# A change to a kernel

A Trainium2 kernel in raw Bass. Each change is traced through the code before it is run; then its result is given, and at the end why.

## The inputs

From the reference program:

~~~python
D_MODEL = 1024
BATCH = 1
SEQ = 256
DEPTH = 2
DEC_BATCH = 8
DEC_SEQ = 1
PAST_LEN = 2048
PAGE_SIZE = 128
PLE_DIM = 256
EPS = 1e-6
ROPE_BASE = 10000.0
CONV_DIM = 512
CONV_WIDTH = 31
CONV_STATE = CONV_WIDTH - 1
RET_HEADS = 4
RET_DK = 128
RET_DV = 256
RET_CHUNK = 128
MLA_HEADS = 8
MLA_Q_LORA = 384
MLA_KV_LORA = 256
MLA_NOPE = 64
MLA_ROPE = 32
MLA_V = 64
MLA_QK = MLA_NOPE + MLA_ROPE
MLA_QBLOCK = 128
D_FF = -(-8 * D_MODEL // (3 * 256)) * 256
IN_SIZES = (2 * CONV_DIM, RET_HEADS * RET_DK, RET_HEADS * RET_DK, RET_HEADS * RET_DV, RET_HEADS * RET_DV,
            MLA_Q_LORA, MLA_KV_LORA, MLA_ROPE, 3 * D_MODEL)
IN_DIM = sum(IN_SIZES)
kernel_name = 'hybrid_conv_retention_mla_decoder_step'
~~~

The reference program's inputs, by name, type and shape:

~~~text
x_prompt: float32 [1, 256, 1024]
x_sample: float32 [8, 1, 1024]
p_prompt: float32 [2, 1, 256, 256]
p_sample: float32 [2, 8, 1, 256]
cache_ckv: float32 [2, 160, 128, 256]
cache_kpe: float32 [2, 160, 128, 32]
state_ret: float32 [2, 8, 4, 128, 256]
state_conv: float32 [2, 8, 30, 512]
page_table: int32 [8, 16]
g_mix: float32 [2, 1024]
w_in: float32 [2, 1024, 7840]
w_dw: float32 [2, 31, 512]
b_dw: float32 [2, 512]
g_cln: float32 [2, 512]
b_cln: float32 [2, 512]
w_conv_out: float32 [2, 512, 1024]
g_rgn: float32 [2, 1024]
w_ret_out: float32 [2, 1024, 1024]
g_qa: float32 [2, 384]
w_uq: float32 [2, 384, 768]
g_qn: float32 [2, 96]
g_kva: float32 [2, 256]
w_uk: float32 [2, 256, 512]
w_uv: float32 [2, 256, 512]
g_kn: float32 [2, 96]
w_mla_out: float32 [2, 512, 1024]
w_out: float32 [2, 1024, 1024]
g_ffn: float32 [2, 1024]
w_gate: float32 [2, 1024, 2816]
w_up: float32 [2, 1024, 2816]
w_down: float32 [2, 2816, 1024]
g_ple: float32 [2, 1024]
w_ple_gate: float32 [2, 1024, 1024]
w_ple_proj: float32 [2, 256, 1024]
~~~

## The kernel

This version passes the check below. Parts that the changes do not touch are left out, as marked.

~~~python
from contextlib import ExitStack
import numpy as np
import concourse.bass as bass
from concourse import mybir
F32 = mybir.dt.float32
F32R = mybir.dt.float32r
I32 = mybir.dt.int32
ALU = mybir.AluOpType
ACT = mybir.ActivationFunctionType
AX = mybir.AxisListType
ds = bass.ds
P = 128
DEPTH, D, TP, NB = 2, 1024, 256, 8
# ... lines 14 to 19 left out
HM, NOPE, ROPE, VD = 8, 64, 32, 64
QK = NOPE + ROPE
QL, KVL = 384, 256
PAST, PAGE = 2048, 128
NT = PAST // PAGE
# ... lines 25 to 54 left out
def build(nc, x_in, p_in, stream, uk_in, uv_in, ukt_in, vec_in, tab_in, cache_in, pages_in, state_in, conv_in,
          y_out, ckv_out, kpe_out, ret_prompt_out, ret_sample_out, conv_prompt_out, conv_sample_out):
    ctx = ExitStack()
    with ctx:
# ... lines 59 to 61 left out
        def at_offset(name, cols, offset, dt=F32, shape=None):
            names[name] = (offset, cols * 4)
            return nc.alloc_sbuf_tensor_at(name, [P] + (shape or [cols]), dt, offset=base + offset)
        def place(name, shape, dt=F32):
            cols = int(np.prod(shape))
            off = top[0]
            top[0] += -(-cols * 4 // 32) * 32
            return at_offset(name, cols, off, dt, list(shape))
        xT = place("xT", [KT, T])
        h_hi = place("h_hi", [KT, T], F32R)
        h_lo = place("h_lo", [KT, T], F32R)
        w_raw = [place(f"w_raw{r}", [8 * P]) for r in range(RING)]
        w_hi = [place(f"w_hi{r}", [8 * P], F32R) for r in range(RING)]
        w_lo = [place(f"w_lo{r}", [8 * P], F32R) for r in range(RING)]
        tab = place("tab", [NTAB])
        vecs = place("vecs", [DEPTH, NVEC])
        vec = place("vec", [NVEC])
        pages = place("pages", [NB * NT], I32)
# ... lines 80 to 87 stand in the diff
        et = place("et", [4, T])
        rstd = place("rstd", [T])
        rsb = place("rsb", [2, T])
        kpe_own = place("kpe_own", [T])
        ckv_own = place("ckv_own", [2, NB])
        own = place("own", [HM, NB])
        qt_hi = place("qt_hi", [NB, 2, HM], F32R)
        qt_lo = place("qt_lo", [NB, 2, HM], F32R)
# ... lines 96 to 103 stand in the diff
        off_g = top[0]
        gate = place("gate", [KT, T])
        off_s = top[0]
        s_hi = place("s_hi", [KT, T], F32R)
        s_lo = place("s_lo", [KT, T], F32R)
        off_u = top[0]
        a_hi = at_offset("a_hi", FT * T, off_g, F32R, [FT, T])
        a_lo = at_offset("a_lo", FT * T, off_g + FT * T * 4, F32R, [FT, T])
        p_raw = at_offset("p_raw", 2 * T, -(-(off_g + 2 * FT * T * 4) // 32) * 32, F32, [2, T])
# ... lines 113 to 134 left out
        KV = KVL + ROPE
        cache = [at_offset(f"cache{i}", NT * KV, (off_u, off_u + NT * KV * 4, off_g)[i], F32, [NT, KV]) for i in range(3)]
        o = off_u + 2 * NT * KV * 4
        vm = at_offset("vm", 2 * 512, o, F32, [2, 512])
        sq = [at_offset(f"sq{i}", 512, names["et"][0] + 2048 * i, F32, [HM, 64]) for i in range(2)]
        o += 4096
        ssq = [at_offset(f"ssq{i}", NT * HM, o + 512 * i, F32, [NT, HM]) for i in range(3)]
        sspe = [at_offset(f"sspe{i}", NT, o + 1536 + 64 * i, F32, [NT]) for i in range(3)]
# ... lines 143 to 151 stand in the diff
        qa_lo = at_offset("qa_lo", 3 * T, off_s + 3 * T * 4, F32R, [3, T])
        ckvT = at_offset("ckvT", 2 * T, off_s + 6 * T * 4, F32, [2, T])
        km = at_offset("km", HM * T, off_s + 8 * T * 4, F32, [HM, T])
        ap_s = [at_offset(f"ap_s{i}", 384, off_ukh + 1536 * i, F32, [384]) for i in range(2)]
        ap_t = [at_offset(f"ap_t{i}", 384, off_ukh + 3072 + 1536 * i, F32, [384]) for i in range(2)]
        oM = at_offset("oM", 4 * T, names["zt"][0], F32, [4, T])
        ct_hi = [at_offset(f"ct_hi{i}", 512, off_ukt + 4096 * i, F32R, [4, P]) for i in range(2)]
        ct_lo = [at_offset(f"ct_lo{i}", 512, off_ukt + 4096 * i + 2048, F32R, [4, P]) for i in range(2)]
        cv_hi, cv_lo = s_hi, s_lo
        a_end = off_g + 2 * FT * T * 4
        total = max(end1, end2, a_end)
        assert base + total <= nc.sbuf_usable_end, (base, total, end1, end2, a_end, nc.sbuf_usable_end)
        ctx.enter_context(nc.sbuf_tensor("arena", [P, (base + total - nc.sbuf_base) // 4 + 1], F32))
        bank = [ctx.enter_context(nc.psum_tensor(f"bank{i}", [P, 512], F32)) for i in range(8)]
        DMA = 16
        class Sem:
            def __init__(self, name, per=1, credit=0):
                self.s = ctx.enter_context(nc.semaphore(name))
                self.per, self.credit = per, credit
            def at(self, l, n):
                return l * self.per + (n + self.credit)
# ... lines 173 to 175 left out
        class Steps:
            def __init__(self):
                self.n = 0
            def one(self):
                self.n += 1
                return 1
# ... lines 182 to 185 left out
        ident = tb("ident", P)
        ones = tb("ones", P)
# ... lines 188 to 283 left out
        uk_high = Sem("uk_high")
        uk_low = Sem("uk_low")
        ck_loaded = [Sem(f"ck_loaded{i}", 16 * NT * ((NB - i + 2) // 3)) for i in range(3)]
        c_kst = Sem("c_kst", NB)
        c_kt = Sem("c_kt", NB)
        c_ktc = Sem("c_ktc", NB)
        c_ksq = Sem("c_ksq", NB)
        c_kss = Sem("c_kss", NB)
        c_q = Sem("c_q", NB)
        q_pe_zeroed = Sem("q_pe_zeroed")
        c_tr = Sem("c_tr", NB * 8)
        c_hi = Sem("c_hi", NB * 8)
        c_lo = Sem("c_lo", NB * 8)
# ... lines 297 to 303 stand in the diff
        t_mx = Sem("t_mx", NB)
        t_mt = Sem("t_mt", NB)
        t_dg = Sem("t_dg", NB)
        t_bc = Sem("t_bc", NB)
        t_shift = Sem("t_shift", NB)
        t_p = Sem("t_p", NB)
        t_l = Sem("t_l", NB)
        t_lat = Sem("t_lat", NB)
# ... lines 312 to 320 left out
        ffn_high = Sem("ffn_high", FT)
        ffn_low = Sem("ffn_low", FT)
        p_high = Sem("p_high")
        p_low = Sem("p_low")
        x_final = Sem("x_final")
        act_step = Sem("act_step")
        dve_step = Sem("dve_step")
# ... lines 328 to 334 stand in the diff
        CUT_P = B0["ffn_in"] // RING * RING + RING
        @block.sync
        def _(sp):
            sp.dma_start(tab[:, :], tab_in).then_inc(tables_loaded.s, DMA)
            sp.dma_start(xT[:, :, :], x_in).then_inc(tables_loaded.s, DMA)
            sp.dma_start(vecs[:, :, :], vec_in).then_inc(tables_loaded.s, DMA)
            sp.dma_start(pages[0:1, :], pages_in).then_inc(tables_loaded.s, DMA)
            sp.wait_ge(tables_loaded.s, 4 * DMA)
            with sp.Fori(0, DEPTH) as l:
# ... lines 344 to 361 left out
                sp.dma_start(uk[:, :, :], uk_in[ds(l, 1)].rearrange("o p c n -> (o p) c n")).then_inc(mla_w_loaded.s, DMA)
# ... lines 363 to 403 left out
                for b in range(3, NB):
                    sp.wait_ge(t_lat.s, t_lat.at(l, b - 2))
# ... lines 406 to 421 left out
        def _(pool):
# ... lines 423 to 434 left out
        def _(pe):
            mm = pe.matmul
            pe.wait_ge(tables_loaded.s, 4 * DMA)
            rot = tb("rot", QK, 0, slice(0, QK))
            def three(out, w, rhs, first, last):
                a = mm(out, w[0], rhs[0], start=first, stop=False)
                mm(out, w[0], rhs[1], start=False, stop=False)
                return a, mm(out, w[1], rhs[0], start=False, stop=last)
            with pe.Fori(0, DEPTH) as l:
                def chunk(c, c_static, run, rhs, M=P, wait_k=None):
                    pe.wait_ge(chunk_free.s, chunk_free.at(l, c - 3))
                    out = bank[c_static % 4][0:M, 0:T]
                    for k, (n, n_static, a) in enumerate(run):
# ... lines 448 to 450 left out
                        if wait_k is not None:
# ... lines 452 to 468 left out
                def token_sums(w):
                    for k in range(KT):
                        pe.wait_ge(x_sq.s, x_sq.at(l, w * KT + k + 1))
                        mm(bank[4][:, 0:T], ones, (et if k < 4 else zt)[:, k % 4, :], start=k == 0, stop=k == KT - 1).then_inc(x_sum.s, 1)
# ... lines 473 to 588 left out
                mm(bank[6][0:QK, 0:T], rot, zt[0:QK, 1, :], start=True, stop=True).then_inc(kr_rot.s, 1)
                def head_sum(k, buf_bank):
# ... lines 591 to 593 left out
                    mm(buf_bank[0:QK, 0:T], ones[0:QK, 0:QK], et[0:QK, k % 4, :], start=True, stop=True).then_inc(hn_sum.s, 1)
# ... lines 595 to 597 left out
                for step in range(HM + 3):
# ... lines 599 to 603 left out
                    if 0 <= hd < HM:
# ... lines 605 to 607 left out
                        mm(bank[4 + hd % 2][0:QK, 0:T], rot, qm[0:QK, hd, :], start=True, stop=True).then_inc(uq_rot.s, 1)
# ... lines 609 to 631 left out
                mm(bank[6][:, 0:HM * NB], ones[0:QK, :], et[0:QK, 0, 0:HM * NB], start=True, stop=True).then_inc(own_sum.s, 1)
# ... lines 633 to 640 left out
                def att_scores(hd):
# ... lines 642 to 645 left out
                    mm(b[:, P:3 * P], qm[0:QK, hd, P:TP], km[0:QK, hd, 0:TP], start=True, stop=True).then_inc(at_s.s, 1)
# ... lines 647 to 652 left out
                for hd in range(HM):
# ... lines 654 to 666 left out
                    mm(bank[7][r, P:TP], vm[:, 1, hd * VD:hd * VD + VD], ap_t[hd % 2][:, TP:TP + P], start=False, stop=True)\
                        .then_inc(at_o.s, 1)
                def front(b, i, tail, turn):
                    ck = ck_loaded[i]
                    pe.wait_ge(ck.s, ck.at(l, (turn + 1) * (DMA * NT)))
                    pe.wait_ge(c_kst.s, c_kst.at(l, b + 1))
                    if tail is not None:
                        pe.wait_ge(c_lo.s, c_lo.at(l, b * 8))
                    for g in range(4):
                        ins = pe.transpose(bank[5][:, g * P:g * P + P], kpe_n[:, 4 * g:4 * g + 4, :].rearrange("p t r -> p (t r)"), ident)
                    ins.then_inc(c_kt.s, 1)
                    def turn_pair(tp):
                        if tp == 1:
                            pe.wait_ge(c_ktc.s, c_ktc.at(l, b + 1))
                        elif tp >= 2:
                            pe.wait_ge(c_lo.s, c_lo.at(l, b * 8 + (tp - 1)))
                        for u in range(2):
                            for c in range(2):
                                q = 2 * u + c
# ... lines 686 to 733 stand in the diff
                pe.wait_ge(uk_low.s, uk_low.at(l, 1))
                front(0, 0, None, 0)
                with pe.Fori(0, 2) as j:
# ... lines 737 to 743 stand in the diff
                    r = slice(hd % 2 * VD, hd % 2 * VD + VD)
                    o = hd // 2 * NB
                    for c in range(2):
                        ins = mm(bank[4][r, o:o + NB], uv[:, c, hd * VD:hd * VD + VD], lat[:, c, hd, :], start=c == 0, stop=c == 1)
                ins.then_inc(uvs_ready.s, 1)
                with pe.Fori(0, 2) as i:
                    group("gate_c", i, h)
# ... lines 751 to 767 left out
        def _(act):
            A = act.activation
            def copy(out, in_, **kw):
                return A(out, in_, ACT.Copy, **kw)
# ... lines 772 to 777 left out
            def sigmoid(out, tmp, z):
                A(tmp, z, ACT.Exp, scale=-1.0).then_inc(act_step.s, asteps.one())
                act.wait_ge(act_step.s, asteps.n)
                A(tmp, tmp, ACT.Ln, bias=1.0).then_inc(act_step.s, asteps.one())
                act.wait_ge(act_step.s, asteps.n)
                return A(out, tmp, ACT.Exp, scale=-1.0)
            def rsqrt_mean(out, total, width):
                A(out, total, ACT.Ln, scale=1.0 / width, bias=EPS).then_inc(act_step.s, asteps.one())
# ... lines 786 to 791 left out
            with act.Fori(0, DEPTH) as l:
                def cut(j, n_static):
# ... lines 794 to 798 left out
                    copy(w_hi[r][:, :], w_raw[r][:, :]).then_inc(w_high.s, 1)
                def split_x(w, gain, there):
                    for k in range(KT):
                        there(k)
                        copy(h_hi[:, k, :], xT[:, k, :], scale=col(gain, k)).then_inc(h_high.s, 1)
                        A((et if k < 4 else zt)[:, k % 4, :], xT[:, k, :], ACT.Square).then_inc(x_sq.s, 1)
# ... lines 805 to 816 left out
                copy(u_smp[:, :, :, 0:30], conv_stage[:, :, :, :]).then_inc(conv_state_placed.s, 1)
# ... lines 818 to 827 left out
                copy(conv_new[:, :, :, :], u_smp[:, :, :, 1:31]).then_inc(conv_new_ready.s, 1)
# ... lines 829 to 838 left out
                copy(k_smp[0:NB, :], bank[6][0:NB, :]).then_inc(k_copied.s, 1)
                with act.Fori(0, 2) as i:
# ... lines 841 to 845 left out
                    copy(v_smp[0:NB, ds(i * 512, 512)], bank[6][0:NB, :]).then_inc(v_copied.s, 1)
# ... lines 847 to 856 left out
                A(et[:, :, :], yconv[:, :, :], ACT.Square).then_inc(cln_sq.s, 1)
                act.wait_ge(cln_sum.s, cln_sum.at(l, 2))
                rsqrt_mean(rsb[:, 0, :], bank[5][:, 0:T], CONV).then_inc(cln_root.s, 1)
# ... lines 860 to 862 left out
                copy(cv_hi[:, 0:CT, :], yconv[:, :, :]).then_inc(conv_high.s, 1)
                act.wait_ge(conv_stored.s, conv_stored.at(l, 32))
                for hd in range(HR):
                    act.wait_ge(ret_o.s, ret_o.at(l, hd + 1))
                    copy(oT[:, 2 * hd:2 * hd + 2, 0:TP], bank[6][:, :].rearrange("p (e t) -> p e t", e=2)).then_inc(ret_oc.s, 1)
                    act.wait_ge(ret_st.s, ret_st.at(l, hd + 1))
                    copy(ret_stage[:, hd, :], bank[7][:, 0:DV]).then_inc(ret_stc.s, 1)
# ... lines 870 to 873 left out
                def gn_square(hd):
# ... lines 875 to 878 left out
                    A(et[:, e:e + 2, :], oT[:, 2 * hd:2 * hd + 2, :], ACT.Square).then_inc(gn_sq.s, 1)
                def gn_rt(hd):
# ... lines 881 to 883 left out
                    rsqrt_mean(rsb[:, hd % 2, :], bank[4 + hd][:, 0:T], DV).then_inc(gn_root.s, 1)
                def gn_hi(hd):
                    act.wait_ge(gn_y.s, gn_y.at(l, hd + 1))
                    copy(s_hi[:, 2 * hd:2 * hd + 2, :], oT[:, 2 * hd:2 * hd + 2, :]).then_inc(gn_high.s, 1)
# ... lines 888 to 915 left out
                for n, width in enumerate((QL, KVL)):
                    act.wait_ge(kvq_sum.s, kvq_sum.at(l, n + 1))
                    rsqrt_mean(rsb[:, n, :], bank[4 + n][:, 0:T], width).then_inc(kvq_root.s, 1)
                def head_square(k, buf):
                    if k >= 4:
                        act.wait_ge(hn_done.s, hn_done.at(l, k - 3))
                    A(et[0:QK, k % 4, :], buf, ACT.Square).then_inc(hn_sq.s, 1)
# ... lines 923 to 936 left out
                for step in range(HM + 2):
                    if step < HM:
                        copy(km[NOPE:QK, step, :], kpe_own[NOPE:QK, :])
                        act.wait_ge(kn_ready.s, kn_ready.at(l, step + 1))
                        copy(km[0:NOPE, step, :], bank[4 + step % 2][0:NOPE, 0:T]).then_inc(kn_copied.s, 1)
# ... lines 942 to 950 left out
                copy(own[:, :, :].rearrange("p b h -> p (b h)"), bank[6][:, 0:HM * NB]).then_inc(own_copied.s, 1)
                act.wait_ge(qt_ready.s, qt_ready.at(l, 1))
                for c in range(2):
                    ins = copy(qt_hi[:, :, c, :], bank[7][:, c * 64:c * 64 + 64].rearrange("p (h b) -> p b h", h=HM))
                ins.then_inc(qt_high.s, 1)
                def att_exp(hd):
                    i = hd % 2
                    act.wait_ge(at_m.s, at_m.at(l, hd + 1))
                    A(ap_s[i][:, 0:P], ap_s[i][:, 0:P], ACT.Exp, scale=ATT_SCALE, bias=small[:, 4 + 2 * i:5 + 2 * i],
                      accum_out=small[:, 8 + 2 * i:9 + 2 * i])
                    A(ap_s[i][:, P:3 * P], ap_s[i][:, P:3 * P], ACT.Exp, scale=ATT_SCALE, bias=small[:, 5 + 2 * i:6 + 2 * i],
                      accum_out=small[:, 9 + 2 * i:10 + 2 * i]).then_inc(at_p.s, 1)
                att_exp(0)
                for hd in range(HM):
                    if hd + 1 < HM:
                        att_exp(hd + 1)
                    act.wait_ge(at_t.s, at_t.at(l, hd + 1))
                    copy(ap_t[hd % 2][:, :], bank[6][:, 0:3 * P]).then_inc(at_tc.s, 1)
                    act.wait_ge(at_o.s, at_o.at(l, hd + 1))
# ... lines 970 to 991 stand in the diff
                    copy(kpeT[:, :, :], bank[5][:, :].rearrange("p (g k) -> p g k", g=4)).then_inc(c_ktc.s, 1)
                    def high(tp):
                        act.wait_ge(c_tr.s, c_tr.at(l, b * 8 + (tp + 1)))
                        copy(ct_hi[tp % 2][:, :, :], bank[4 + tp % 2][:, :].rearrange("p (q k) -> p q k", q=4)).then_inc(c_hi.s, 1)
                    high(0)
                    for tp in range(NT // 2):
                        if tp + 1 < NT // 2:
                            high(tp + 1)
                        for u in range(2):
                            t = 2 * tp + u
                            act.wait_ge(c_kn.s, c_kn.at(l, b * NT + (t + 1)))
                            if t == 0:
# ... lines 1004 to 1025 stand in the diff
                    for u in range(3):
                        front(j * 3 + (u + 1), (u + 1) % 3, j * 3 + u, j + (u + 2) // 3)
                    asteps_restart()
# ... lines 1029 to 1034 stand in the diff
                copy(s_hi[:, 4:8, :], oM[:, :, :]).then_inc(mla_high.s, 1)
                asteps_restart()
                with act.Fori(0, 2) as i:
                    exps("gate_c", i, range(4))
                    asteps_restart()
                for k in range(KT):
                    if k % 2 == 0:
                        cut(0, B0["mla_out"] + k // 2 + 3)
                    act.wait_ge(mix_done.s, mix_done.at(l, k + 1 if k < 4 else KT))
                    copy(s_hi[:, k, :], mix[:, k, :]).then_inc(mix_high.s, 1)
# ... lines 1045 to 1049 left out
                with act.Fori(0, 2 * FT // 4) as i:
                    exps("ffn_in", i, (0,))
                    for u in range(2):
                        cut(i, B0["ffn_in"] + 2 * u + 1 + 3)
                        act.wait_ge(ffn_a.s, ffn_a.at(l, i * 2 + (u + 1)))
                        copy(a_hi[:, ds(i * 2 + u, 1), :].rearrange("p o t -> p (o t)"), zt[:, 2 * u, :]).then_inc(ffn_high.s, 1)
# ... lines 1056 to 1064 left out
                copy(p_hi[:, :, :], p_raw[:, :, :]).then_inc(p_high.s, 1)
# ... lines 1066 to 1073 left out
        def _(v):
# ... lines 1075 to 1080 left out
            tt, stt = v.tensor_tensor, v.scalar_tensor_tensor
# ... lines 1082 to 1088 left out
            with v.Fori(0, DEPTH) as l:
# ... lines 1090 to 1095 left out
                def take(stage, i, r, out=None, rows=P, rs=rstd[:, :], s=None):
# ... lines 1097 to 1099 left out
                    tt(out, bank[c % 4][0:rows, 0:T], rs[0:rows, :], ALU.mult).then_inc(chunk_free.s, 1)
# ... lines 1101 to 1104 left out
                def taps(ct, i, r):
                    for j in range(4):
                        w = 4 * r + j
                        stt(yconv[:, ct, 0:TP], u_ext[:, ct, ds(i * 16 + w, TP)],
                               vec[:, ds(i * 16 + (VEC["w_dw"] + ct * 32 + w), 1)], yconv[:, ct, 0:TP], ALU.mult, ALU.add).then_inc(dve_step.s, steps.one())
# ... lines 1110 to 1118 left out
                def gated_sum(stage, done=None, first=False):
                    with v.Fori(0, 2) as i:
                        for r in range(4):
# ... lines 1122 to 1134 left out
                            else:
                                ins.then_inc(dve_step.s, steps.one())
                        steps_restart()
                def add_to_x(stage):
                    with v.Fori(0, 2) as i:
                        for r in range(4):
# ... lines 1141 to 1143 left out
                            tt(x, bank[c % 4][:, 0:T], x, ALU.add).then_inc(chunk_free.s, 1)
# ... lines 1145 to 1147 left out
                v.memset(u_ext[:, :, 0:30], 0.0).then_inc(dve_step.s, steps.one())
                v.memset(u_ext[:, :, 30 + TP:288], 0.0).then_inc(dve_step.s, steps.one())
                steps_restart()
                with v.Fori(0, 2) as i:
                    for r in range(4):
                        take("glu", i, r)
                        if r % 2:
# ... lines 1155 to 1157 left out
                            tt(flat(u_ext[:, ds(m, 1), 30:30 + TP]), zt[:, r - 1, 0:TP], et[:, r, 0:TP], ALU.mult).then_inc(dve_step.s, steps.one())
                            tt(u_smp[:, ds(m, 1), :, 30:31].rearrange("p o b w -> p (o b w)"), zt[:, r - 1, TP:T], et[:, r, TP:T], ALU.mult).then_inc(dve_step.s, steps.one())
# ... lines 1160 to 1166 left out
                v.tensor_reduce(small[:, 0:CT * NB], conv_prod[:, :, :, :].rearrange("p c b w -> p (c b) w"), AX.X, ALU.add).then_inc(dve_step.s, steps.one())
                v.wait_ge(dve_step.s, steps.n)
                steps_restart()
                with v.Fori(0, 2) as i:
                    for r in range(4):
# ... lines 1172 to 1176 left out
                        tt(et[:, r, :], zt[:, r, :], cos, ALU.mult).then_inc(dve_step.s, steps.one())
                        tt(qk[lo, ds(i * 4 + r, 1), :].rearrange("p o t -> p (o t)"), zt[hi, r, :], tab[hi, ds(i * T + TAB["rope_s"], T)], ALU.mult).then_inc(dve_step.s, steps.one())
                        tt(qk[hi, ds(i * 4 + r, 1), :].rearrange("p o t -> p (o t)"), zt[lo, r, :], tab[lo, ds(i * T + TAB["rope_s"], T)], ALU.mult).then_inc(dve_step.s, steps.one())
# ... lines 1180 to 1196 left out
                with v.Fori(0, 2) as i:
                    for r in range(5):
                        if r < 4:
                            take("rg", i, r)
                        if r:
                            q = r - 1
                            sigmoid_there(i * 4 + (E0["rg"] + q))
                            tt(flat(rgs[:, ds(i * 4 + q, 1), :]), zt[:, q, :], et[:, q, :], ALU.mult).then_inc(dve_step.s, steps.one())
# ... lines 1205 to 1208 left out
                tt(ys, ys, small[:, 0:CT * NB].rearrange("p (c b) -> p c b", c=CT), ALU.add).then_inc(conv_done.s, 1)
# ... lines 1210 to 1214 left out
                for c in range(CT):
                    stt(yconv[:, c, :], yconv[:, c, :], col("g_cln", c), rsb[:, 0, :], ALU.mult, ALU.mult).then_inc(dve_step.s, steps.one())
# ... lines 1217 to 1223 left out
                tt(cv_lo[:, 0:CT, :], yconv[:, :, :], cv_hi[:, 0:CT, :].bitcast(F32), ALU.subtract).then_inc(conv_split.s, 1)
# ... lines 1225 to 1231 left out
                        v.tensor_scalar(k_mask[i][0:NB, :], k_smp[0:NB, :], tab[0:NB, ds(b + TAB["ident"], 1)], None, ALU.mult)\
# ... lines 1233 to 1243 left out
                for hd in range(HR):
                    v.wait_ge(gn_sum.s, gn_sum.at(l, hd + 1))
                    o = oT[:, 2 * hd:2 * hd + 2, :]
                    stt(o, bank[4 + hd][:, 0:T].unsqueeze(1).broadcast_to([P, 2, T]), -1.0 / DV, o, ALU.mult, ALU.add).then_inc(gn_c.s, 1)
                for hd in range(HR):
# ... lines 1249 to 1251 left out
                    tt(o, o, r.unsqueeze(1).broadcast_to([P, 2, T]), ALU.mult).then_inc(dve_step.s, steps.one())
# ... lines 1253 to 1257 left out
                    tt(s_lo[:, 2 * hd:2 * hd + 2, :], o, s_hi[:, 2 * hd:2 * hd + 2, :].bitcast(F32), ALU.subtract).then_inc(gn_low.s, 1)
# ... lines 1259 to 1284 left out
                tt(kpe_own[pe_rows, :], bank[6][pe_rows, 0:T], m_sin, ALU.mult).then_inc(dve_step.s, steps.one())
                tt(zt[pe_rows, 1, :], zt[pe_rows, 1, :], m_cos, ALU.mult).then_inc(dve_step.s, steps.one())
                v.wait_ge(dve_step.s, steps.n)
                tt(kpe_own[pe_rows, :], kpe_own[pe_rows, :], zt[pe_rows, 1, :], ALU.add).then_inc(kpe_ready.s, 1)
                def head_norm(k, buf, gain):
                    v.wait_ge(hn_root.s, hn_root.at(l, k + 1))
                    r = et[0:QK, k % 4, :]
                    stt(buf, buf, col(gain)[0:QK, :], r, ALU.mult, ALU.mult).then_inc(hn_done.s, 1)
                for step in range(HM + 4):
                    if step < HM:
                        c = C0["uq"] + step
                        v.wait_ge(chunk_ready.s, chunk_ready.at(l, c + 1))
                        tt(qm[0:QK, step, :], bank[c % 4][0:QK, 0:T], rsb[0:QK, 0, :], ALU.mult).then_inc(chunk_free.s, 1)
                    hd = step - 1
                    if 0 <= hd < HM:
                        v.wait_ge(uq_rot.s, uq_rot.at(l, hd + 1))
                        q = qm[pe_rows, hd, :]
                        tt(zt[pe_rows, hd % 4, :], bank[4 + hd % 2][pe_rows, 0:T], m_sin, ALU.mult).then_inc(dve_step.s, steps.one())
                        tt(q, q, m_cos, ALU.mult).then_inc(dve_step.s, steps.one())
                        v.wait_ge(dve_step.s, steps.n)
                        tt(q, q, zt[pe_rows, hd % 4, :], ALU.add).then_inc(q_roped.s, 1)
# ... lines 1306 to 1316 left out
                for q in range(4):
                    v.tensor_copy(qpe4[32 * q:32 * q + 32, :, :], et[pe_rows, 1, 0:64].rearrange("p (h b) -> p b h", h=HM)).then_inc(dve_step.s, steps.one())
                v.tensor_copy(ckv_own[:, :, :], ckvT[:, :, TP:T]).then_inc(dve_step.s, steps.one())
# ... lines 1320 to 1325 left out
                def att_max(hd):
                    i = hd % 2
                    v.wait_ge(at_s.s, at_s.at(l, hd + 1))
                    tt(ap_s[i][:, :], bank[4 + i][:, 0:384], tb("mask", 384), ALU.add).then_inc(dve_step.s, steps.one())
                    v.wait_ge(dve_step.s, steps.n)
                    v.tensor_reduce(small[:, 0:1], ap_s[i][:, 0:P], AX.X, ALU.max).then_inc(dve_step.s, steps.one())
                    v.tensor_reduce(small[:, 1:2], ap_s[i][:, P:3 * P], AX.X, ALU.max).then_inc(dve_step.s, steps.one())
                    v.wait_ge(dve_step.s, steps.n)
                    v.tensor_scalar(small[:, 4 + 2 * i:6 + 2 * i], small[:, 0:2], -ATT_SCALE, None, ALU.mult).then_inc(at_m.s, 1)
                def att_div(hd):
                    i = hd % 2
                    v.wait_ge(at_p.s, at_p.at(l, hd + 1))
                    v.reciprocal(small[:, 8 + 2 * i:10 + 2 * i], small[:, 8 + 2 * i:10 + 2 * i]).then_inc(dve_step.s, steps.one())
                    v.wait_ge(dve_step.s, steps.n)
                    v.tensor_scalar(ap_s[i][:, 0:P], ap_s[i][:, 0:P], small[:, 8 + 2 * i:9 + 2 * i], None, ALU.mult)
                    v.tensor_scalar(ap_s[i][:, P:3 * P], ap_s[i][:, P:3 * P], small[:, 9 + 2 * i:10 + 2 * i], None, ALU.mult)\
                        .then_inc(at_n.s, 1)
                att_max(0)
                for hd in range(HM):
                    if hd + 1 < HM:
# ... lines 1346 to 1352 stand in the diff
                    def low(tp):
                        v.wait_ge(c_hi.s, c_hi.at(l, b * 8 + (tp + 1)))
                        tt(ct_lo[tp % 2][:, :, :], bank[4 + tp % 2][:, :].rearrange("p (q k) -> p q k", q=4),
                           ct_hi[tp % 2][:, :, :].bitcast(F32), ALU.subtract).then_inc(c_lo.s, 1)
                    low(0)
                    for tp in range(NT // 2):
                        if tp + 1 < NT // 2:
# ... lines 1360 to 1365 stand in the diff
                            tail_step(tail, (0, 1, 3, 5, 6, 7).index(tp))
                def tail_step(tail, step):
                    b, i = tail
                    if step == 0:
                        v.wait_ge(c_ss.s, c_ss.at(l, b * NT + NT))
                        v.wait_ge(c_kss.s, c_kss.at(l, b + 1))
                        tt(kn_r[:, :, :], ssq[i][:, :, :], sspe[i][:, :].unsqueeze(2).broadcast_to([P, NT, HM]), ALU.add)\
# ... lines 1373 to 1392 stand in the diff
                    elif step == 4:
# ... lines 1394 to 1406 stand in the diff
                            ins = tt(lat[:, c, :, ds(b, 1)].rearrange("p h o -> p (h o)"), small[:, 64 + 8 * c:72 + 8 * c], small[:, 56:64], ALU.mult)
                        ins.then_inc(t_fin.s, 1)
                steps_restart()
                front(0, 0, None)
                steps_restart()
                with v.Fori(0, 2) as j:
                    for u in range(3):
                        front(j * 3 + (u + 1), (u + 1) % 3, (j * 3 + u, u))
                    steps_restart()
                front(NB - 1, 1, (NB - 2, 0))
                for step in range(6):
                    tail_step((NB - 1, 1), step)
                v.wait_ge(mla_high.s, mla_high.at(l, 1))
                tt(s_lo[:, 4:8, :], oM[:, :, :], s_hi[:, 4:8, :].bitcast(F32), ALU.subtract).then_inc(mla_split.s, 1)
# ... lines 1421 to 1425 left out
                for k in range(KT):
                    v.wait_ge(mix_high.s, mix_high.at(l, k + 1))
                    tt(s_lo[:, k, :], mix[:, k, :], s_hi[:, k, :].bitcast(F32), ALU.subtract).then_inc(mix_low.s, 1)
# ... lines 1429 to 1432 left out
                with v.Fori(0, 2 * FT // 4) as i:
# ... lines 1434 to 1437 left out
                    for u in range(2):
# ... lines 1439 to 1444 left out
                        tt(zt[:, g, :], zt[:, g, :], et[:, g, :], ALU.mult).then_inc(dve_step.s, steps.one())
# ... lines 1446 to 1453 left out
                tt(p_lo[:, :, :], p_raw[:, :, :], p_hi[:, :, :].bitcast(F32), ALU.subtract).then_inc(p_low.s, 1)
                gates("ple_gate")
                with v.Fori(0, 2) as i:
                    for r in range(4):
# ... lines 1458 to 1463 left out
                        tt(x, x, zt[:, r, :], ALU.add).then_inc(dve_step.s, steps.one())
                    steps_restart()
            v.sem_inc(x_final.s, 1)
def constants():
# ... lines 1468 to 1474 left out
    def put(name, a, rows=slice(0, P), off=0):
# ... lines 1476 to 1496 left out
    half = ROPE // 2
# ... lines 1498 to 1502 left out
def kernel(x_prompt, x_sample, p_prompt, p_sample, cache_ckv, cache_kpe, state_ret, state_conv, page_table,
# ... lines 1504 to 1507 left out
    A = np.asarray
# ... lines 1509 to 1517 left out
    def layer_stream(l):
# ... lines 1519 to 1521 left out
        glu_a, glu_g, rq, rk, rv, rg, q_a, kv_a, _, ga, gb, gc = part
# ... lines 1523 to 1540 left out
    def vectors(l):
        def cols(g, n):
# ... lines 1543 to 1584 left out
~~~

## The check

Each version is built for the chip and then run in the instruction-level simulator with its race detector on. The run must end, and the outputs must be finite and agree with the reference within bounds. A version can fail by a data race, a semaphore race, a deadlock, NaN or inf, wrong values, a read of memory that it has not written, or a refusal by the build. The simulator fills memory that was never written with NaN and refuses most reads of bytes that still belong to an earlier tile.

## Change 1, to the kernel above

~~~diff
--- before.py
+++ after.py
@@ -80,8 +80,10 @@
         uk = place("uk", [2, 512])
         uv = place("uv", [2, 512])
         off_ukh = top[0]
-        uk_hi = place("uk_hi", [2, 512], F32R)
-        uk_lo = place("uk_lo", [2, 512], F32R)
+        UKW = 512 + HM
+        UKA, UKB = slice(0, 256 + HM), slice(256 + HM, UKW)
+        uk_hi = place("uk_hi", [2, UKW], F32R)
+        uk_lo = place("uk_lo", [2, UKW], F32R)
         off_ukt = top[0]
         uk_t = place("uk_t", [HM, 256])
         zt = place("zt", [4, T])
@@ -96,8 +98,6 @@
         qpe4 = place("qpe4", [NB, HM])
         lat = place("lat", [2, HM, NB])
         small = place("small", [96])
-        q_hi = [place(f"q_hi{i}", [2, HM], F32R) for i in range(3)]
-        q_lo = [place(f"q_lo{i}", [2, HM], F32R) for i in range(3)]
         q_pe = [place(f"q_pe{i}", [4, HM]) for i in range(3)]
         off_mix = top[0]
         mix = place("mix", [KT, T])
@@ -143,9 +143,12 @@
         kn_r = at_offset("kn_r", NT * HM, o + 1728, F32, [NT, HM])
         sc = at_offset("sc", NT * HM, o + 2240, F32, [NT, HM])
         pr = at_offset("pr", NT * HM, o + 2752, F32, [NT, HM])
+        scores = [at_offset(f"scores{i}", NT * HM, o + 3264 + 512 * i, F32, [NT, HM]) for i in range(3)]
+        scores_pe = [at_offset(f"scores_pe{i}", NT * HM, off_g + NT * KV * 4 + 512 * i, F32, [NT, HM]) for i in range(3)]
+        latn = at_offset("latn", KVL, names["rsb"][0])
         kpeT = at_offset("kpeT", 512, o - 4096, F32, [4, P])
         kpe_n = at_offset("kpe_n", 512, o - 2048, F32, [NT, ROPE])
-        end2 = o + 3264
+        end2 = o + 4800
         qm = at_offset("qm", HM * T, off_g, F32, [HM, T])
         sqg = at_offset("sqg", 5 * T, off_g, F32, [5, T])
         qa_hi = at_offset("qa_hi", 3 * T, off_s, F32R, [3, T])
@@ -297,7 +300,11 @@
         c_kn = Sem("c_kn", NB * NT)
         c_sq = Sem("c_sq", NB * NT)
         c_ss = Sem("c_ss", NB * NT)
-        c_sc = Sem("c_sc", NB)
+        c_sr = Sem("c_sr", NB * NT)
+        c_pe = Sem("c_pe", NB)
+        c_pec = Sem("c_pec", NB)
+        t_cp = Sem("t_cp", NB)
+        t_tr = Sem("t_tr", NB)
         t_tot = Sem("t_tot", NB)
         t_root = Sem("t_root", NB)
         t_s = Sem("t_s", NB)
@@ -328,7 +335,6 @@
         y_stored = Sem("y_stored", 16)
         GATES = ("gate_a", "gate_b", "gate_c", "ple_gate")
         GATE_OF = {"conv_out": "gate_a", "ret_out": "gate_b", "mla_out": "gate_c"}
-        SCORES = (6, 7, 3)
         block = ctx.enter_context(nc.Block())
         CUT_RET = (B0["conv_out"] + RING) // RING * RING
         CUT_CACHE = (B0["gate_c"] + RING) // RING * RING
@@ -686,48 +692,48 @@
                                 ins = pe.transpose(bank[4 + tp % 2][:, q * P:q * P + P], cache[i][:, 2 * tp + u, c * P:c * P + P], ident)
                         ins.then_inc(c_tr.s, 1)
                     turn_pair(0)
+                    turn_pair(1)
+                    for g in range(4):
+                        ins = mm(bank[6][:, i * P + g * 32:i * P + g * 32 + 32], kpeT[:, g, :], q_pe[i][:, :, :].rearrange("p r h -> p (r h)"),
+                                 start=True, stop=True)
+                    ins.then_inc(c_pe.s, 1)
                     pe.wait_ge(c_q.s, c_q.at(l, b + 1))
                     for tp in range(NT // 2):
-                        if tp + 1 < NT // 2:
+                        if 0 < tp < NT // 2 - 1:
                             turn_pair(tp + 1)
                         pe.wait_ge(c_lo.s, c_lo.at(l, b * 8 + (tp + 1)))
-                        if tp == 0:
-                            pe.wait_ge(c_ktc.s, c_ktc.at(l, b + 1))
                         for u in range(2):
                             t = 2 * tp + u
-                            o = bank[SCORES[i]][:, t * HM:t * HM + HM]
-                            for c in range(2):
-                                q = 2 * u + c
-                                three(o, (ct_hi[tp % 2][:, q, :], ct_lo[tp % 2][:, q, :]), (q_hi[i][:, c, :], q_lo[i][:, c, :]), c == 0, False)
-                            ins = mm(o, kpeT[:, t // 4, :], q_pe[i][:, t % 4, :], start=False, stop=True)
-                            if t == NT - 1:
-                                ins.then_inc(c_sc.s, 1)
                             if tail is not None or t >= 2:
                                 pe.wait_ge(c_sq.s, c_sq.at(l, b * NT + (t - 1)))
-                            for c in range(2):
-                                q = 2 * u + c
-                                _, ins = three(bank[u][:, :], (ct_hi[tp % 2][:, q, :], ct_lo[tp % 2][:, q, :]),
-                                               (uk_hi[:, c, :], uk_lo[:, c, :]), c == 0, c == 1)
+                                pe.wait_ge(c_sr.s, c_sr.at(l, b * NT + (t - 1)))
+                            for half, cols in enumerate((UKA, UKB)):
+                                for c in range(2):
+                                    q = 2 * u + c
+                                    _, ins = three(bank[2 * u + half][:, 0:cols.stop - cols.start], (ct_hi[tp % 2][:, q, :], ct_lo[tp % 2][:, q, :]),
+                                                   (uk_hi[:, c, cols], uk_lo[:, c, cols]), c == 0, c == 1)
                             ins.then_inc(c_kn.s, 1)
-                        if tail is not None and tp in (2, 4, 7):
-                            tail_step(tail, (2, 4, 7).index(tp))
+                        if tail is not None and tp in (2, 4, 6, 7):
+                            tail_step(tail, (2, 4, 6, 7).index(tp))
                 def tail_step(tail, step):
                     b, i = tail[0], tail[1]
                     if step == 0:
                         pe.wait_ge(t_mx.s, t_mx.at(l, b + 1))
-                        pe.transpose(bank[2][0:HM, 0:P], small[:, 0:8], ident).then_inc(t_mt.s, 1)
+                        pe.transpose(bank[7][0:HM, KVL:KVL + P], small[:, 0:8], ident).then_inc(t_mt.s, 1)
                     elif step == 1:
                         pe.wait_ge(t_dg.s, t_dg.at(l, b + 1))
-                        mm(bank[2][:, P:P + HM], ones[0:HM, :], small[0:HM, 16:24], start=True, stop=True).then_inc(t_bc.s, 1)
+                        mm(bank[7][:, 392:392 + HM], ones[0:HM, :], small[0:HM, 16:24], start=True, stop=True).then_inc(t_bc.s, 1)
+                    elif step == 2:
+                        pe.wait_ge(t_p.s, t_p.at(l, b + 1))
+                        for t in range(NT):
+                            mm(bank[7][0:HM, 0:KVL], pr[:, t, :], cache[i][:, t, 0:KVL], start=t == 0, stop=t == NT - 1)
+                        pe.wait_ge(t_l.s, t_l.at(l, b + 1))
+                        mm(bank[7][:, 400:400 + HM], ones, small[:, 48:56], start=True, stop=True).then_inc(t_lat.s, 1)
                     else:
-                        pe.wait_ge(t_p.s, t_p.at(l, b + 1))
-                        pe.wait_ge(t_l.s, t_l.at(l, b + 1))
-                        mm(bank[2][:, P + 8:P + 16], ones, small[:, 48:56], start=True, stop=True)
+                        pe.wait_ge(t_cp.s, t_cp.at(l, b + 1))
                         for c in range(2):
-                            for t in range(NT):
-                                ins = mm(bank[2][:, P + 16 + c * HM:P + 24 + c * HM], cache[i][:, t, c * P:c * P + P], pr[:, t, :],
-                                         start=t == 0, stop=t == NT - 1)
-                        ins.then_inc(t_lat.s, 1)
+                            ins = mm(bank[7][:, 408 + c * HM:416 + c * HM], latn[0:HM, c * P:c * P + P], ident[0:HM, 0:HM], start=True, stop=True)
+                        ins.then_inc(t_tr.s, 1)
                 pe.wait_ge(chunk_free.s, chunk_free.at(l, C0["gate_c"]))
                 pe.wait_ge(at_tc.s, at_tc.at(l, HM))
                 pe.wait_ge(at_oc.s, at_oc.at(l, HM))
@@ -737,7 +743,7 @@
                     for u in range(3):
                         front(j * 3 + (u + 1), (u + 1) % 3, (j * 3 + u, u), j + (u + 1) // 3)
                 front(NB - 1, 1, (NB - 2, 0), 2)
-                for step in range(3):
+                for step in range(4):
                     tail_step((NB - 1, 1), step)
                 pe.wait_ge(t_fin.s, t_fin.at(l, NB))
                 for hd in range(HM):
@@ -970,22 +976,21 @@
                     r = slice(hd % 2 * VD, hd % 2 * VD + VD)
                     copy(oM[r, hd // 2, 0:TP], bank[7][r, 0:TP]).then_inc(at_oc.s, 1)
                 act.wait_ge(own_stored.s, own_stored.at(l, 32))
-                copy(uk_hi[:, :, :], uk[:, :, :]).then_inc(uk_high.s, 1)
+                copy(uk_hi[:, :, 0:256], uk[:, :, 0:256])
+                copy(uk_hi[:, :, UKB], uk[:, :, 256:512]).then_inc(uk_high.s, 1)
                 def gather_rope(b, i, turn):
                     ck = ck_loaded[i]
                     act.wait_ge(ck.s, ck.at(l, (turn + 1) * (DMA * NT)))
                     if not isinstance(b, int) or b:
                         act.wait_ge(c_ksq.s, c_ksq.at(l, b))
-                    copy(kpe_n[:, :, :], cache[i][:, :, KVL:KV]).then_inc(c_kst.s, 1)
-                def front(b, i, tail, follows):
-                    copy(q_hi[i][:, :, :], qt_hi[:, ds(b, 1)].rearrange("p o c h -> p (o c) h").bitcast(F32))
-                    copy(q_lo[i][:, :, :], qt_lo[:, ds(b, 1)].rearrange("p o c h -> p (o c) h").bitcast(F32))
                     for r in range(4):
                         rows = slice(r * ROPE, r * ROPE + ROPE)
-                        ins = copy(q_pe[i][rows, r, :], qpe4[rows, ds(b, 1), :].rearrange("p o h -> p (o h)"))
-                    ins.then_inc(c_q.s, 1)
-                    if tail is not None:
-                        act.wait_ge(c_ss.s, c_ss.at(l, b * NT))
+                        copy(q_pe[i][rows, r, :], qpe4[rows, ds(b, 1), :].rearrange("p o h -> p (o h)"))
+                    copy(kpe_n[:, :, :], cache[i][:, :, KVL:KV]).then_inc(c_kst.s, 1)
+                def next_q(b):
+                    copy(uk_hi[:, :, 256:256 + HM], qt_hi[:, ds(b, 1)].rearrange("p o c h -> p (o c) h").bitcast(F32))
+                    copy(uk_lo[:, :, 256:256 + HM], qt_lo[:, ds(b, 1)].rearrange("p o c h -> p (o c) h").bitcast(F32)).then_inc(c_q.s, 1)
+                def front(b, i, tail, follows):
                     act.wait_ge(c_kst.s, c_kst.at(l, b + 1))
                     A(sq[0][:, :, :].rearrange("p h n -> p (h n)"), kpe_n[:, :, :].rearrange("p t r -> p (t r)"), ACT.Square).then_inc(c_ksq.s, 1)
                     act.wait_ge(c_kt.s, c_kt.at(l, b + 1))
@@ -1004,22 +1009,33 @@
                                 act.wait_ge(c_kss.s, c_kss.at(l, b + 1))
                             elif t >= 2 or tail is not None:
                                 act.wait_ge(c_ss.s, c_ss.at(l, b * NT + (t - 1)))
-                            A(sq[u][:, :, :], bank[u][:, :].rearrange("p (h n) -> p h n", h=HM), ACT.Square).then_inc(c_sq.s, 1)
+                            if t == NT - 1 and follows is not None:
+                                next_q(b + 1)
+                            for half in range(2):
+                                ins = A(sq[u][:, 4 * half:4 * half + 4, :], bank[2 * u + half][:, 0:256].rearrange("p (h n) -> p h n", h=4), ACT.Square)
+                            ins.then_inc(c_sq.s, 1)
+                            copy(scores[i][:, t, :], bank[2 * u][:, 256:256 + HM]).then_inc(c_sr.s, 1)
                         if tp == 4 and follows is not None:
                             gather_rope(b + 1, (i + 1) % 3, follows)
                         if tail is not None and tp == 0:
                             tail_root(tail)
                         if tail is not None and tp == 5:
                             tail_exp(tail)
+                        if tail is not None and tp == 6:
+                            tail_copy(tail)
                 def tail_root(b):
                     act.wait_ge(t_tot.s, t_tot.at(l, b + 1))
                     rsqrt_mean(kn_r[:, :, :], kn_r[:, :, :], QK).then_inc(t_root.s, 1)
+                def tail_copy(b):
+                    act.wait_ge(t_lat.s, t_lat.at(l, b + 1))
+                    copy(latn[0:HM, :], bank[7][0:HM, 0:KVL]).then_inc(t_cp.s, 1)
                 def tail_exp(b):
                     act.wait_ge(t_shift.s, t_shift.at(l, b + 1))
                     A(pr[:, :, :], sc[:, :, :], ACT.Exp, scale=ATT_SCALE)
                     A(small[:, 40:48], small[:, 32:40], ACT.Exp, scale=ATT_SCALE).then_inc(t_p.s, 1)
                 act.wait_ge(qt_low.s, qt_low.at(l, 1))
                 gather_rope(0, 0, 0)
+                next_q(0)
                 front(0, 0, None, 0)
                 asteps_restart()
                 with act.Fori(0, 2) as j:
@@ -1029,6 +1045,7 @@
                 front(NB - 1, 1, NB - 2, None)
                 tail_root(NB - 1)
                 tail_exp(NB - 1)
+                tail_copy(NB - 1)
                 act.wait_ge(uvs_ready.s, uvs_ready.at(l, 1))
                 copy(oM[:, :, TP:T], bank[4][:, 0:4 * NB].rearrange("p (q b) -> p q b", q=4)).then_inc(uvs_copied.s, 1)
                 act.wait_ge(uvs_copied.s, uvs_copied.at(l, 1))
@@ -1346,7 +1363,8 @@
                         att_max(hd + 1)
                     att_div(hd)
                 v.wait_ge(uk_high.s, uk_high.at(l, 1))
-                tt(uk_lo[:, :, :], uk[:, :, :], uk_hi[:, :, :].bitcast(F32), ALU.subtract).then_inc(uk_low.s, 1)
+                tt(uk_lo[:, :, 0:256], uk[:, :, 0:256], uk_hi[:, :, 0:256].bitcast(F32), ALU.subtract)
+                tt(uk_lo[:, :, UKB], uk[:, :, 256:512], uk_hi[:, :, UKB].bitcast(F32), ALU.subtract).then_inc(uk_low.s, 1)
                 def front(b, i, tail):
                     v.wait_ge(c_ksq.s, c_ksq.at(l, b + 1))
                     v.tensor_reduce(sspe[i][:, :], sq[0][:, :, :].rearrange("p h (a r) -> p (h a) r", r=ROPE), AX.X, ALU.add).then_inc(c_kss.s, 1)
@@ -1360,6 +1378,9 @@
                             low(tp + 1)
                         for u in range(2):
                             t = 2 * tp + u
+                            if t == 0:
+                                v.wait_ge(c_pe.s, c_pe.at(l, b + 1))
+                                v.tensor_copy(scores_pe[i][:, :, :].rearrange("p t h -> p (t h)"), bank[6][:, i * P:i * P + P]).then_inc(c_pec.s, 1)
                             v.wait_ge(c_sq.s, c_sq.at(l, b * NT + (t + 1)))
                             v.tensor_reduce(ssq[i][:, t, :], sq[u][:, :, :], AX.X, ALU.add).then_inc(c_ss.s, 1)
                         if tail is not None and tp in (0, 1, 3, 5, 6, 7):
@@ -1373,20 +1394,23 @@
                             .then_inc(t_tot.s, 1)
                     elif step == 1:
                         v.wait_ge(t_root.s, t_root.at(l, b + 1))
-                        v.wait_ge(c_sc.s, c_sc.at(l, b + 1))
-                        tt(sc[:, :, :], bank[SCORES[i]][:, 0:NT * HM].rearrange("p (t h) -> p t h", t=NT), kn_r[:, :, :], ALU.mult).then_inc(dve_step.s, steps.one())
+                        v.wait_ge(c_sr.s, c_sr.at(l, b * NT + NT))
+                        v.wait_ge(c_pec.s, c_pec.at(l, b + 1))
+                        tt(scores[i][:, :, :], scores[i][:, :, :], scores_pe[i][:, :, :], ALU.add).then_inc(dve_step.s, steps.one())
+                        v.wait_ge(dve_step.s, steps.n)
+                        tt(sc[:, :, :], scores[i][:, :, :], kn_r[:, :, :], ALU.mult).then_inc(dve_step.s, steps.one())
                         v.wait_ge(dve_step.s, steps.n)
                         v.tensor_reduce(small[:, 0:8], sc[:, :, :].rearrange("p t h -> p h t"), AX.X, ALU.max).then_inc(t_mx.s, 1)
                     elif step == 2:
                         v.wait_ge(t_mt.s, t_mt.at(l, b + 1))
-                        v.tensor_reduce(small[0:HM, 8:9], bank[2][0:HM, 0:P], AX.X, ALU.max).then_inc(dve_step.s, steps.one())
+                        v.tensor_reduce(small[0:HM, 8:9], bank[7][0:HM, KVL:KVL + P], AX.X, ALU.max).then_inc(dve_step.s, steps.one())
                         v.wait_ge(dve_step.s, steps.n)
                         v.tensor_scalar(small[0:HM, 16:24], ident[0:HM, 0:HM], small[0:HM, 8:9], None, ALU.mult).then_inc(t_dg.s, 1)
                     elif step == 3:
                         v.wait_ge(t_bc.s, t_bc.at(l, b + 1))
                         o = flat(own[:, ds(b, 1), :])
                         m = small[:, 24:32]
-                        tt(m, bank[2][:, P:P + HM], o, ALU.max).then_inc(dve_step.s, steps.one())
+                        tt(m, bank[7][:, 392:392 + HM], o, ALU.max).then_inc(dve_step.s, steps.one())
                         v.wait_ge(dve_step.s, steps.n)
                         tt(sc[:, :, :], sc[:, :, :], m.unsqueeze(1).broadcast_to([P, NT, HM]), ALU.subtract).then_inc(dve_step.s, steps.one())
                         tt(small[:, 32:40], o, m, ALU.subtract).then_inc(t_shift.s, 1)
@@ -1394,13 +1418,13 @@
                         v.wait_ge(t_p.s, t_p.at(l, b + 1))
                         v.tensor_reduce(small[:, 48:56], pr[:, :, :].rearrange("p t h -> p h t"), AX.X, ALU.add).then_inc(t_l.s, 1)
                     else:
-                        v.wait_ge(t_lat.s, t_lat.at(l, b + 1))
-                        tt(small[:, 56:64], bank[2][:, P + 8:P + 16], small[:, 40:48], ALU.add).then_inc(dve_step.s, steps.one())
+                        v.wait_ge(t_tr.s, t_tr.at(l, b + 1))
+                        tt(small[:, 56:64], bank[7][:, 400:400 + HM], small[:, 40:48], ALU.add).then_inc(dve_step.s, steps.one())
                         v.wait_ge(dve_step.s, steps.n)
                         v.reciprocal(small[:, 56:64], small[:, 56:64]).then_inc(dve_step.s, steps.one())
                         v.wait_ge(dve_step.s, steps.n)
                         for c in range(2):
-                            stt(small[:, 64 + 8 * c:72 + 8 * c], small[:, 40:48], ckv_own[:, c, ds(b, 1)], bank[2][:, P + 16 + c * HM:P + 24 + c * HM],
+                            stt(small[:, 64 + 8 * c:72 + 8 * c], small[:, 40:48], ckv_own[:, c, ds(b, 1)], bank[7][:, 408 + c * HM:416 + c * HM],
                                       ALU.mult, ALU.add).then_inc(dve_step.s, steps.one())
                         v.wait_ge(dve_step.s, steps.n)
                         for c in range(2):
~~~

### Trace

1. The hunks, in order.
 - Layout: `uk_hi` and `uk_lo` widen to `[2, 520]`, with `UKA` = 0:264 and `UKB` = 264:520. `q_hi` and `q_lo` go.
 - Offsets: new `scores[3]`, `scores_pe[3]` (behind `cache[2]`) and `latn` (over `rsb`). `end2` rises by 1536.
 - Semaphores: `c_sc` goes. `c_sr`, `c_pe`, `c_pec`, `t_cp`, `t_tr` arrive, and `SCORES` is dropped.
 - PE: rope scores go to bank 6, `three` writes banks 0 to 3 in halves, the tail moves to bank 7 and has four steps.
 - ACT: `uk_hi` is split in two copies; `q_pe` copies move into `gather_rope`; `next_q` is new; the head of `front` loses the q copies and a `c_ss` wait; squares go by halves, and a copy to `scores` and `tail_copy` are added.
 - DVE: `uk_lo` in two pieces, `scores_pe` copy, tail reads from `scores` and bank 7.

2. Widened weights. Columns 0:256 hold heads 0-3, 256:264 the query, 264:520 heads 4-7. Does every column have a writer before PE reads it? `uk_low` covers the DVE columns, and `next_q(0)` fills 256:264 of both buffers before `pe.wait_ge(c_q.s, ...)` passes. `c_q` gets 1 + 7 = 8 increments for `NB` = 8, since `follows` is None only for the last batch. `next_q(b + 1)` overwrites at t = 15 after ACT waited `c_kn` = b*16+16, so PE has finished with batch b. The aliases `ap_s` and `ap_t` end at 6144 bytes and their last readers precede `at_o`, which ACT awaited. Closed.

3. Rope scores. `kpeT[:, g, :]` has partition (t%4)*32+r, and `q_pe` is block diagonal, so output column r*8+h of group g is tile 4g+r. Flat that is t*8+h, matching `scores_pe`. Bank 6 columns i*128..i*128+127 stay under 384. Could PE write bank 6 for b+1 while DVE reads it for b? DVE issues its copy at t = 0, before `low(2)`, and PE's next front awaits `c_lo` = (b+1)*8. The Trainium skill's PSUM page calls the VectorE queue strict FIFO, so the copy is behind that count. `q_pe[i]` is filled before the `kpe_n` copy that raises `c_kst`, which PE awaits. Closed.

4. Main products. For u = 0 banks 0 and 1, for u = 1 banks 2 and 3. Each is one accumulation group of 264 or 256 columns in its own bank, `start` at c = 0. Under 512 fp32, so it fits one bank. At t = 2 PE awaits `c_sq` = 1 and `c_sr` = 1 of the batch, which cover the squares of both halves and the score copy of t = 0. At t = 0 of a later batch, count b*16-1 covers t = 14 of the batch before. At t = 0 of batch 0, `chunk_free` for the chunks before `gate_c` frees the four banks. Transposes: `turn_pair(0)`, `(1)` up front, then 2..7 for tp 1..6; eight in all. Closed.

5. Tail. PE steps fall at tp 2, 4, 6, 7. Can ACT's `tail_copy` at tp 6 block PE's step 2? Step 2 needs `t_p` (ACT, tp 5) and `t_l` (DVE step 4, tp 6, after `c_sq` of t = 13, which ACT raised before `tail_copy`). ACT then gets `t_lat`; PE step 3 at tp 7 gets `t_cp`; DVE step 5 gets `t_tr`. No cycle. In bank 7 the latent sum is 0:256, the maxima 256:384, then 392, 400, 408..423: disjoint, and no second group opens within the latent group. `latn[0:HM, cP:cP+P]` times an 8x8 identity gives [128, 8]. Cache slots are released at `t_lat`, after step 2 read them. Closed.

6. Score storage. `scores_pe` sits at `off_g` + 18432..19967, inside the range of `km` and `s_lo`. `km` is last read by the prompt attention, which PE ends before the `c_pe` increment DVE waits on. `s_lo[:, 4:8]` starts at `off_g` + 16896 + 4224 = 21120, above it. `scores[i]` is reused after three batches, by which time the tail has consumed it. Closed.

7. Removed block in ACT's `front`. The old head, before the rope square, held
 `if tail is not None: act.wait_ge(c_ss.s, c_ss.at(l, b * NT))`.
 The new head is only `act.wait_ge(c_kst.s, c_kst.at(l, b + 1))` followed by `A(sq[0][:, :, :]..., kpe_n..., ACT.Square)`. What did the removed wait guard? `sq[0]`, which DVE reads with `v.tensor_reduce(ssq[i][:, t, :], sq[u][:, :, :], ...)` for every even t. Is that read still ordered before the overwrite?

8. Batch 0 into batch 1, by hand.
 - t = 14 (u = 0): ACT waits `c_ss` = 13, writes `sq[0]`, raises `c_sq` to 15.
 - DVE, on `c_sq` = 15, reads `sq[0]` and will raise `c_ss` to 15.
 - t = 15 (u = 1): ACT waits `c_ss` = 14, which covers reads of t = 0..13 only, writes `sq[1]`, copies scores.
 - `front(1, ...)`: ACT waits `c_kst` = 2, raised by ACT itself in `gather_rope` at tp 4, and writes `sq[0]`.
 No wait for `c_ss` = 15 stands between.

9. Does another path order it? `c_kn` = 16 comes from PE, whose t = 15 waits are `c_sq` = 14, `c_sr` = 14 and `c_lo` = 8. `low(7)` is issued by DVE at tp 6, before its t = 14 reduce, so `c_lo` = 8 says nothing of that read. The tail waits of ACT lie at tp 0, 5 and 6, before t = 14. The `c_kss` wait at t = 0 and the `c_ss` wait at t = 1 of batch 1 come after the rope square has been issued. The body of `asteps_restart` is left out, but none is called between the fronts of u = 0, 1, 2, so batch 1 to 2 has the same gap whatever it does. The DVE read and the ACT write of `sq[0]` are unordered.

10. Remaining places. `kpe_n` is guarded by `c_ksq` and, as regards PE, by `c_kn` of the batch. The space sum depends on unprinted totals; growth is about 1.3 KiB net and cannot be formed.

11. Weighing. Counts, layouts and the new tail hold together. The dropped `c_ss` wait leaves a write-after-read on `sq[0]` between ScalarE and VectorE at each batch boundary, on every schedule without an ordering edge. Values could be right when DVE happens to be quick, but a race detector on ordering should report it. The forecast is a data race, met first at a front after batch 0.

Verdict before the run: it fails with a data race (chance of passing: 6 in 100).

### Result

The version failed with a data race.

~~~text
RaceCondition: Single-core race (core 0)
WRITE(sq0_121) without proper synchronization with prior op READ(sq0_121) which is DVE instruction #505, but this WRITE is only synchronized with DVE instructions through #504.
Prior Instruction I-12419 : DVE TensorReduce wait:S[c_sq]>=R[DVE_tmp_12416] out=[dt.float32@ssq0_123_set+112:[[128, 128], [1, 8]]] in=[dt.float32@sq0_121_set:[[512, 128], [64, 8], [1, 64]]] op=AluOpType.add axis=AxisListType.X  update:S[c_ss]++1
Current Instruction I-8583 : ACT Activation wait:S[c_kst]>=R[Activation_tmp_8580] out=[dt.float32@sq0_121_set:[[512, 128], [1, 512]]] in=[dt.float32@kpe_n_140_set:[[512, 128], [1, 512]], 0, 1, 0] func=ActivationFunctionType.Square  update:S[c_ksq]++1
~~~

## Trying a fix

Steps 7 to 9 found this fault. READ #505 is DVE's `TensorReduce` of `sq0` for t = 14, its `out` at `ssq0` offset 112 = 14 * 8; the WRITE is ACT's rope `Square`, waiting only `c_kst`. ACT must await `c_ss` = `b * NT` first.

~~~diff
--- before.py
+++ after.py
@@ -992,4 +992,6 @@
                     copy(uk_lo[:, :, 256:256 + HM], qt_lo[:, ds(b, 1)].rearrange("p o c h -> p (o c) h").bitcast(F32)).then_inc(c_q.s, 1)
                 def front(b, i, tail, follows):
+                    if tail is not None:
+                        act.wait_ge(c_ss.s, c_ss.at(l, b * NT))
                     act.wait_ge(c_kst.s, c_kst.at(l, b + 1))
                     A(sq[0][:, :, :].rearrange("p h n -> p (h n)"), kpe_n[:, :, :].rearrange("p t r -> p (t r)"), ACT.Square).then_inc(c_ksq.s, 1)
~~~

The restored wait counts all sixteen reduces of the previous batch, so both `sq` buffers are read before the rope square. DVE needs only increments that ACT has already issued, so no cycle forms. The query copies stay in `next_q`, and no count or size changes. The risk is a second fault behind the first: left-out aliases of the grown space, or the new bank 7 tail, which the stopped run need not have finished. Chance of passing: 85 in 100.

The patched version passed the check.

The run confirms the cure: with the wait back, the patched version, not run on a chip, shows no race in the simulator. It proves no other hunk alone. On its way to that count DVE also waits on PE's `c_pe`, `t_mt` and `t_bc`, so "only increments that ACT has already issued" leaves these out; PE raises them before the `c_kn` that ACT awaited at t = 15, so still no cycle forms. The patch orders more than needed: "ACT must await `c_ss` = `b * NT` first" is too strong, since `b * NT - 1` covers t = 14. It gives up overlapping DVE's t = 15 reduce of `sq[1]` with the rope square. A wait at t = 1 guards `sq[1]` already.

## Why change 1 failed

Before the change, `act.wait_ge(c_ss.s, c_ss.at(l, b * NT))` at the head of ACT's `front` held the rope square back until DVE had read both `sq` buffers.

The deciding rule is in the Trainium skill's architecture page: engines are parallel, and unsynchronised access to one memory is a hazard. A chip could therefore have the square overwrite `sq[0]` under DVE's read and corrupt the sum for tile 14.

The trace in hindsight. Step 7 found the dropped wait, and steps 8 and 9 decided the case; the run and the patched version bear them out.

Step 9 left open whether the unprinted body of `asteps_restart` orders batch 0 before batch 1. The message names `sq0` and `ssq0`, so i = 0, which fits batches 0, 3 and 6; it does not say which boundary was caught. An `asteps_restart()` call stands in ACT's code after each of these three batches, so the message also shows that the call does not order the read. The patched version keeps the other changed lines that steps 2 to 6 closed, and no fault was reported in them. The trace named no second fault.

To carry over. When a change removes a semaphore wait, list every buffer that the wait protected and look for another path that orders each access. For a two-slot buffer shared between engines, recount which slot the remaining waits cover at the boundary between batches.
